# Reordering the start of the layer-1 MLP: operand preparation, early Strassen products and the first output products

A Trainium2 kernel in Tile, reviewed for correctness before it was run.

## The reference

~~~python
import jax, jax.numpy as jnp
from jax import lax
import numpy as np
D_MODEL = 1024
BATCH = 1
SEQ = 1024
DEPTH = 2
DEC_BATCH = 8
DEC_SEQ = 1
PAST_LEN = 8192
PAGE_SIZE = 128
N_MIXERS = 2
N_CONV_LAYERS = (DEPTH + 1) // 2
N_RWKV_LAYERS = DEPTH // 2
N_META = 16
CONV_WIDTH = 31
CONV_BUF = CONV_WIDTH - 1
HEAD_SIZE = 64
N_HEADS = D_MODEL // HEAD_SIZE
D_FF = 4 * D_MODEL
DECAY_LORA = 64
AAA_LORA = 64
GATE_LORA = 128
RMS_EPS = 1e-6
LN_EPS = 1e-5
GN_EPS = 64e-5
L2_EPS = 1e-12
kernel_name = "hybrid_conformer_conv_rwkv7_step"
def _rmsnorm(x, g):
    xf = x.astype(jnp.float32)
    y = xf * lax.rsqrt(jnp.mean(xf * xf, axis=-1, keepdims=True) + RMS_EPS)
    return (y * g.astype(jnp.float32)).astype(x.dtype)
def _conformer_conv(h, buf, w_pw1, b_pw1, w_dw, b_dw, ln_g, ln_b, w_pw2, b_pw2):
    u = h @ w_pw1 + b_pw1
    u = u[..., :D_MODEL] * jax.nn.sigmoid(u[..., D_MODEL:])
    full = jnp.concatenate([buf.astype(u.dtype), u], axis=1)
    c = lax.conv_general_dilated(
        full, w_dw[:, None, :].astype(full.dtype), window_strides=(1,), padding='VALID',
        dimension_numbers=('NWC', 'WIO', 'NWC'), feature_group_count=D_MODEL) + b_dw
    cf = c.astype(jnp.float32)
    mu = jnp.mean(cf, axis=-1, keepdims=True)
    var = jnp.mean(jnp.square(cf - mu), axis=-1, keepdims=True)
    cn = ((cf - mu) * lax.rsqrt(var + LN_EPS) * ln_g.astype(jnp.float32) + ln_b.astype(jnp.float32)).astype(h.dtype)
    out = jax.nn.silu(cn) @ w_pw2 + b_pw2
    return out, full[:, -CONV_BUF:]
def _wkv7_step(S, inp):
    r_t, w_t, k_t, v_t, kk_t, a_t = inp
    sa = jnp.einsum('bhvk,bhk->bhv', S, -kk_t)
    S = (S * w_t[:, :, None, :] + sa[..., None] * (kk_t * a_t)[:, :, None, :]
         + v_t[..., None] * k_t[:, :, None, :])
    y = jnp.einsum('bhvk,bhk->bhv', S, r_t)
    return S, y
def _rwkv7(h, shift_prev, S0, x_mix, w_r, w_k, w_v, w_o, w0, w1, w2, a0, a1, a2,
           g1, g2, k_k, k_a, r_k, gn_g, gn_b):
    B, T, _ = h.shape
    f32 = jnp.float32
    prev = jnp.concatenate([shift_prev[:, None, :].astype(h.dtype), h[:, :-1]], axis=1)
    xx = prev - h
    xr = h + xx * x_mix[0]
    xw = h + xx * x_mix[1]
    xk = h + xx * x_mix[2]
    xv = h + xx * x_mix[3]
    xa = h + xx * x_mix[4]
    xg = h + xx * x_mix[5]
    r = (xr @ w_r).astype(f32)
    k = (xk @ w_k).astype(f32)
    v = (xv @ w_v).astype(f32)
    w_log = -jax.nn.softplus(-(w0 + jnp.tanh(xw @ w1) @ w2).astype(f32)) - 0.5
    decay = jnp.exp(-jnp.exp(w_log))
    a = jax.nn.sigmoid((a0 + (xa @ a1) @ a2).astype(f32))
    g = jax.nn.sigmoid(xg @ g1) @ g2
    hs = (B, T, N_HEADS, HEAD_SIZE)
    kk = (k * k_k.astype(f32)).reshape(hs)
    kk = kk / jnp.maximum(jnp.sqrt(jnp.sum(kk * kk, axis=-1, keepdims=True)), L2_EPS)
    k = k * (1.0 + (a - 1.0) * k_a.astype(f32))
    r, k, v, decay, a = (t.reshape(hs) for t in (r, k, v, decay, a))
    xs = tuple(jnp.moveaxis(t, 1, 0) for t in (r, decay, k, v, kk, a))
    S_final, ys = lax.scan(_wkv7_step, S0.astype(f32), xs)
    y = jnp.moveaxis(ys, 0, 1)
    mu = jnp.mean(y, axis=-1, keepdims=True)
    var = jnp.mean(jnp.square(y - mu), axis=-1, keepdims=True)
    yn = ((y - mu) * lax.rsqrt(var + GN_EPS)).reshape(B, T, D_MODEL)
    yn = yn * gn_g.astype(f32) + gn_b.astype(f32)
    bonus = (jnp.sum(r * k * r_k.astype(f32), axis=-1, keepdims=True) * v).reshape(B, T, D_MODEL)
    out = ((yn + bonus).astype(h.dtype) * g) @ w_o
    return out, h[:, -1], S_final.astype(S0.dtype)
def _sqrelu_mlp(h, w_in, w_out):
    return jnp.square(jax.nn.relu(h @ w_in)) @ w_out
def _trunk(h, conv_bufs, shift_bufs, wkv_states, norm_mix, norm_mlp, norm_final,
           conv_params, rwkv_params, w_mlp_in, w_mlp_out):
    new_conv, new_shift, new_wkv = [], [], []
    for i in range(DEPTH):
        j = i // N_MIXERS
        hn = _rmsnorm(h, norm_mix[i])
        if i % N_MIXERS == 0:
            out, buf = _conformer_conv(hn, conv_bufs[j], *[p[j] for p in conv_params])
            new_conv.append(buf)
        else:
            out, sh, S = _rwkv7(hn, shift_bufs[j], wkv_states[j], *[p[j] for p in rwkv_params])
            new_shift.append(sh)
            new_wkv.append(S)
        h = h + out
        h = h + _sqrelu_mlp(_rmsnorm(h, norm_mlp[i]), w_mlp_in[i], w_mlp_out[i])
    return (_rmsnorm(h, norm_final), jnp.stack(new_conv, 0), jnp.stack(new_shift, 0),
            jnp.stack(new_wkv, 0))
def setup_inputs(seed: int = 0) -> dict:
    key = jax.random.key(seed)
    ks = iter(jax.random.split(key, 64))
    D = D_MODEL
    NC = N_CONV_LAYERS
    NR = N_RWKV_LAYERS
    def nrm(shape, scale):
        return jax.random.normal(next(ks), shape, jnp.float32) * scale
    def uni(shape, lo, hi):
        return jax.random.uniform(next(ks), shape, jnp.float32, lo, hi)
    return {
        "x_prompt": nrm((BATCH, SEQ, D), 1.0),
        "x_sample": nrm((DEC_BATCH, DEC_SEQ, D), 1.0),
        "state_conv": nrm((NC, DEC_BATCH, CONV_BUF, D), 0.5),
        "state_shift": nrm((NR, DEC_BATCH, D), 1.0),
        "state_wkv": nrm((NR, DEC_BATCH, N_HEADS, HEAD_SIZE, HEAD_SIZE), 0.3),
        "meta_tokens": nrm((N_META, D), 1.0),
        "norm_mix": 1.0 + nrm((DEPTH, D), 0.05),
        "norm_mlp": 1.0 + nrm((DEPTH, D), 0.05),
        "norm_final": 1.0 + nrm((D,), 0.05),
        "conv_w_pw1": nrm((NC, D, 2 * D), D ** -0.5),
        "conv_b_pw1": nrm((NC, 2 * D), 0.02),
        "conv_w_dw": nrm((NC, CONV_WIDTH, D), CONV_WIDTH ** -0.5),
        "conv_b_dw": nrm((NC, D), 0.02),
        "conv_ln_g": 1.0 + nrm((NC, D), 0.05),
        "conv_ln_b": nrm((NC, D), 0.02),
        "conv_w_pw2": nrm((NC, D, D), D ** -0.5),
        "conv_b_pw2": nrm((NC, D), 0.02),
        "rwkv_x_mix": uni((NR, 6, D), 0.0, 1.0),
        "rwkv_w_r": nrm((NR, D, D), D ** -0.5),
        "rwkv_w_k": nrm((NR, D, D), D ** -0.5),
        "rwkv_w_v": nrm((NR, D, D), D ** -0.5),
        "rwkv_w_o": nrm((NR, D, D), D ** -0.5),
        "rwkv_w0": uni((NR, D), -3.0, 1.0),
        "rwkv_w1": nrm((NR, D, DECAY_LORA), 0.5 * D ** -0.5),
        "rwkv_w2": nrm((NR, DECAY_LORA, D), 0.5 * DECAY_LORA ** -0.5),
        "rwkv_a0": nrm((NR, D), 0.1),
        "rwkv_a1": nrm((NR, D, AAA_LORA), 0.5 * D ** -0.5),
        "rwkv_a2": nrm((NR, AAA_LORA, D), 0.5 * AAA_LORA ** -0.5),
        "rwkv_g1": nrm((NR, D, GATE_LORA), D ** -0.5),
        "rwkv_g2": nrm((NR, GATE_LORA, D), GATE_LORA ** -0.5),
        "rwkv_k_k": 0.85 + nrm((NR, D), 0.05),
        "rwkv_k_a": 1.0 + nrm((NR, D), 0.05),
        "rwkv_r_k": nrm((NR, N_HEADS, HEAD_SIZE), 0.1),
        "rwkv_gn_g": 1.0 + nrm((NR, D), 0.05),
        "rwkv_gn_b": nrm((NR, D), 0.02),
        "w_mlp_in": nrm((DEPTH, D, D_FF), D ** -0.5),
        "w_mlp_out": nrm((DEPTH, D_FF, D), D_FF ** -0.5),
    }
def reference(x_prompt, x_sample, state_conv, state_shift, state_wkv, meta_tokens,
              norm_mix, norm_mlp, norm_final,
              conv_w_pw1, conv_b_pw1, conv_w_dw, conv_b_dw, conv_ln_g, conv_ln_b,
              conv_w_pw2, conv_b_pw2,
              rwkv_x_mix, rwkv_w_r, rwkv_w_k, rwkv_w_v, rwkv_w_o, rwkv_w0, rwkv_w1, rwkv_w2,
              rwkv_a0, rwkv_a1, rwkv_a2, rwkv_g1, rwkv_g2, rwkv_k_k, rwkv_k_a, rwkv_r_k,
              rwkv_gn_g, rwkv_gn_b,
              w_mlp_in, w_mlp_out):
    conv_params = (conv_w_pw1, conv_b_pw1, conv_w_dw, conv_b_dw, conv_ln_g, conv_ln_b,
                   conv_w_pw2, conv_b_pw2)
    rwkv_params = (rwkv_x_mix, rwkv_w_r, rwkv_w_k, rwkv_w_v, rwkv_w_o, rwkv_w0, rwkv_w1, rwkv_w2,
                   rwkv_a0, rwkv_a1, rwkv_a2, rwkv_g1, rwkv_g2, rwkv_k_k, rwkv_k_a, rwkv_r_k,
                   rwkv_gn_g, rwkv_gn_b)
    B = x_prompt.shape[0]
    dt = x_prompt.dtype
    meta = jnp.broadcast_to(meta_tokens[None].astype(dt), (B, N_META, D_MODEL))
    hp = jnp.concatenate([meta, x_prompt], axis=1)
    zero_conv = jnp.zeros((N_CONV_LAYERS, B, CONV_BUF, D_MODEL), dt)
    zero_shift = jnp.zeros((N_RWKV_LAYERS, B, D_MODEL), dt)
    zero_wkv = jnp.zeros((N_RWKV_LAYERS, B, N_HEADS, HEAD_SIZE, HEAD_SIZE), state_wkv.dtype)
    yp, conv_prompt, shift_prompt, wkv_prompt = _trunk(
        hp, zero_conv, zero_shift, zero_wkv, norm_mix, norm_mlp, norm_final,
        conv_params, rwkv_params, w_mlp_in, w_mlp_out)
    y_prompt = yp[:, N_META:]
    y_sample, conv_sample, shift_sample, wkv_sample = _trunk(
        x_sample, state_conv, state_shift, state_wkv, norm_mix, norm_mlp, norm_final,
        conv_params, rwkv_params, w_mlp_in, w_mlp_out)
    return (y_prompt, y_sample, conv_prompt, shift_prompt, wkv_prompt,
            conv_sample, shift_sample, wkv_sample)
_drawn_inputs = setup_inputs
def setup_inputs(seed=0):
    import zlib
    import numpy as np
    out = dict(_drawn_inputs(seed))
    spreads = {}
    factors = {'conv_b_pw1': 2.681, 'conv_ln_b': 3.063, 'rwkv_gn_g': 3.55, 'rwkv_gn_b': 8.0}
    for name, (base, spread) in spreads.items():
        noise = np.random.default_rng([zlib.crc32(name.encode()), seed]).standard_normal(out[name].shape)
        drawn = base * np.exp(spread * noise) if base else spread * noise
        out[name] = __import__('jax').numpy.asarray(drawn.astype(out[name].dtype))
    for name, factor in factors.items():
        out[name] = (out[name] * factor).astype(out[name].dtype)
    return out
~~~

## The kernel before

This version passed the check below.

Parts that the change does not touch are left out, as marked.

~~~python
from contextlib import ExitStack, nullcontext
from itertools import chain, cycle
import concourse.bass as bass
import concourse.tile as tile
from concourse import mybir
from concourse.masks import make_identity
F32 = mybir.dt.float32
F32R = mybir.dt.float32r
BF16 = mybir.dt.bfloat16
AF = mybir.ActivationFunctionType
ALU = mybir.AluOpType
AX = mybir.AxisListType
PSUM = bass.MemoryType.PSUM
P = 128
D = 1024
KT = D // P
DFF = 4096
META = 16
SEQ = 1024
DEC = 8
NP_TOK = META + SEQ
T = NP_TOK + DEC
CW = 31
CB = CW - 1
HS = 64
NCH = 1 + SEQ // HS
# ... lines 27 to 30 left out
CHUNKS = [(1, 4), (5, 4), (9, 4), (13, 4)]
N2 = 352
G2 = [(16, 328), (344, 352), (696, 352)]
DECAY_SCALE = 0.6065306597126334
RMS_EPS = 1e-6
LN_EPS = 1e-5
GN_EPS = 64e-5
L2_EPS = 1e-12
HALF = [slice(0, HS), slice(HS, P)]
def hybrid_step(tc, x_prompt, x_sample, state_conv, state_shift, state_wkv, meta_tokens,
# ... lines 41 to 50 left out
    with ctx:
        def pool(stack, name, bufs, **kw):
            return stack.enter_context(tc.tile_pool(name=name, bufs=bufs, reuse_waits="tile", **kw))
        consts = pool(ctx, "consts", 1)
        ident = consts.tile([P, P], F32, name="ident")
        make_identity(nc, ident)
        ones_d = consts.tile([P, P], F32, name="ones_d")
        nc.vector.memset(ones_d, 1.0 / D)
        eps_t = consts.tile([P, 4], F32, name="eps_t")
# ... lines 60 to 63 left out
        d_x2 = dram.tile([P, KT, G0[2][1]], F32, name="d_x2")
        d_h = dram.tile([P, KT, T], F32, name="d_h")
        d_hn = dram.tile([P, KT, T], F32, name="d_hn")
        d_ab = dram.tile([NCH, P, KT, 2, 2 * HS], F32, name="d_ab")
        d_v = dram.tile([NCH * HS, D], F32, name="d_v")
        d_bv = dram.tile([P, KT, T], F32, name="d_bv")
        d_g = dram.tile([P, KT, T], F32, name="d_g")
        d_y = dram.tile([DEC, D], F32, name="d_y")
        d_z = dram.tile([P, KT, T], F32, name="d_z")
        d_n = dram.tile([NCH, KT, P, 32], F32, name="d_n")
        d_p = dram.tile([NCH, KT, P, 32], F32, name="d_p")
        d_dec = dram.tile([6, DEC, D], F32, name="d_dec")
        d_lr = dram.tile([P, KT, 2, P], F32, name="d_lr")
# ... lines 77 to 102 left out
        pvec = consts.tile([P, ntile * P], F32, name="pvec")
# ... lines 104 to 112 left out
        def stat(name, tag, bufs, w=None):
            return cur["stat"].tile([P, w or cur["n"]], F32, name=name, tag=tag, bufs=bufs)
        def open_weights(stack, raw_bufs, bufs, tag):
# ... lines 116 to 118 left out
            cur["bufs"] = bufs
        kept_place = tc.keep_in_program_order
        def split(hi, lo, src, eng_lo):
            nc.scalar.copy(hi, src)
            return eng_lo.tensor_sub(lo, src, hi.bitcast(F32))
        def load_raw(src, shape, name):
            a, b = shape
            raw = cur["raw"].tile([P, 8 * P], F32, name=f"{name}_raw", tag="raw")
            nc.sync.dma_start(raw[:, :a * b].rearrange("p (a b) -> p a b", a=a), src)
            return raw
        def load_w(src, shape, name, eng_lo, tag="w", raw=None, keep=False):
# ... lines 130 to 134 left out
            else:
                nb = cur["bufs"][tag]
                hi = cur["wsp"].tile([P, 8 * P], F32R, name=f"{name}_hi", tag=tag + "h", bufs=nb)
                lo = cur["wsp"].tile([P, 8 * P], F32R, name=f"{name}_lo", tag=tag + "l", bufs=nb)
            cast = nc.scalar.copy(hi[:, :a * b], raw[:, :a * b])
            if keep:
                kept_place(cast)
            step = 2 * P if eng_lo is nc.gpsimd else a * b
            for c in range(0, a * b, step):
# ... lines 144 to 164 left out
        UK = KT // 2
        def bank(name, tag="mm"):
            return cur[tag].tile([P, 512], F32, name=name, tag=tag)
# ... lines 168 to 178 left out
        def unit(src, name, keep=False):
# ... lines 180 to 185 left out
            if keep:
                kept_place(cast)
            step = 2 * P // b
            for i in range(0, a, step):
# ... lines 190 to 193 left out
        def new_acts(pl, name, nmax):
            return [[pl.tile([P, nmax], F32R, name=f"{name}_{q}{k}", tag=f"act{q}{k}") for k in range(KT)] for q in "hl"]
        def new_act(pl, name, nmax, tag="act"):
            return (pl.tile([P, KT, nmax], F32R, name=f"{name}_h", tag=f"{tag}h"),
                    pl.tile([P, KT, nmax], F32R, name=f"{name}_l", tag=f"{tag}l"))
        def tt(name, tag):
            return cur["tmp"].tile([P, cur["n"]], F32, name=name, tag=tag)
# ... lines 201 to 280 left out
        MLP_POINTS = 6 * DFF // P
        MLP2_POINTS = 11 * DFF // P
        HP = 0
        HA = 0
        HR = 0
        def mlp(layer, groups, lag, eng_w, eng_h, fill=None, done=None):
# ... lines 287 to 296 left out
            def inp(j, w, group):
                gn, hv, n, ah, al, rs, hid_pool = group
                if j % 2 == 0:
                    hid[gn, j // 2] = [hid_pool.tile([P, 2, cur["wide"]], F32R, name=f"h{q}{layer}{gn}_{j}", tag=f"h{q}") for q in "hl"]
                hh, hl = hid[gn, j // 2]
                ps = dense(w, (ah, al), n, f"in{layer}_{j}_{gn}", fill)
                with tc.high_priority(offset=HR):
                    s = ps[:, :n]
                    nc.vector.scalar_tensor_tensor(s, s, 0.0, rs()[:, :n], op0=ALU.max, op1=ALU.mult)
                    nc.scalar.activation(s, s, AF.Square)
                    low = split(hh[:, j % 2, :n], hl[:, j % 2, :n], s, eng_h)
                    marks.setdefault(f"hl{gn}", []).append(low.ins)
            def out(b, i, w, group):
                gn, hv, n, ah, al, rs, hid_pool = group
                hh, hl = hid[gn, b]
                for m in range(4):
                    ps = bank(f"out{layer}_{b}_{gn}_{4 * i + m}")
                    for j in range(2):
                        mm3(ps[:, :n], [part[:, j, m * P:(m + 1) * P] for part in w], (hh[:, j, :n], hl[:, j, :n]), j == 0, j == 1)
                    with tc.high_priority(offset=HA):
                        total = nc.vector.tensor_add(hv[:, 4 * i + m, :], hv[:, 4 * i + m, :], ps[:, :n])
                    marks.setdefault(f"out{gn}", []).append(total.ins)
                    if fill:
                        fill()
            def outs(b):
                for i, w in enumerate(load_out(b)):
                    for group in groups:
                        out(b, i, w, group)
            last = nj - 1
            for j in range(last):
# ... lines 327 to 330 left out
                if b >= 0 and odd:
                    outs(b)
                if fill:
                    fill()
            left = range((last - lag) // 2, nj // 2 - 1)
            w = load_in(last)
            if left:
                for group in groups:
                    inp(last, w, group)
                for b in left:
                    outs(b)
            wo = list(load_out(nj // 2 - 1))
            for group in groups:
# ... lines 344 to 349 left out
        with ExitStack() as l0:
# ... lines 351 to 360 left out
            wdw = upool.tile([P, KT, CW], F32, name="wdw")
            u = [upool.tile([P, KT, CB + N0], F32, name=f"u{g}") for g in range(3)]
            udec = upool.tile([P, KT, DEC], F32, name="udec")
# ... lines 364 to 383 left out
            def load_x(pl, g):
                tiles = []
                for i, (c, w, parts) in enumerate(segments(g)):
                    xt = pl.tile([P, D], F32, name=f"xt{g}_{i}", tag="xt")
                    for r0, src in parts:
                        nc.sync.dma_start(xt[r0:r0 + src.shape[0], :], src)
                    junk = pl.tile([P, D], BF16, name=f"xj{g}_{i}", tag="xj", bufs=1)
# ... lines 391 to 399 left out
            def stage_vecs(i):
                st = cur["raw"].tile([P, D], F32, name=f"stg{i}", tag="raw")[:, :P]
# ... lines 402 to 410 left out
            def load_dw():
                wst = cur["raw"].tile([P, D], F32, name="wst", tag="raw")[:CW, :]
# ... lines 413 to 469 left out
            def conv(g):
                n, ug = prompt_of(g), u[g]
                for pair in range(0, KT, 2):
                    ms = (pair, pair + 1)
                    acc = {m: psc.tile([P, 512], F32, name=f"cv{g}_{m}", tag="cv") for m in ms}
# ... lines 475 to 492 left out
            def conv_dec(c, c_col):
                sd = [decp.tile([P, D], F32, name=f"sdec{i}", tag="st", bufs=2)[:4 * CB, :] for i in range(2)]
# ... lines 495 to 497 left out
                for m in range(KT):
                    win = decp.tile([P, DEC, CW], F32, name=f"win{m}", tag="win")
# ... lines 500 to 505 left out
                    nc.vector.tensor_mul(win, win, wdw[:, m:m + 1, :].broadcast_to([P, DEC, CW]))
                    kept_place(nc.sync.dma_start(o_conv_sample[0, m, 0:CB - 1, :], state_conv[0, m, 1:CB, :]))
                    rd = decp.tile([P, DEC], F32, name=f"rd{m}", tag="rd")
                    nc.vector.tensor_reduce(rd, win, axis=AX.X, op=ALU.add)
                    nc.scalar.activation(c[:, m, c_col:c_col + DEC], rd, AF.Identity, bias=vec("b_dw", m))
                    yield 1
            def conv_states():
                st = decp.tile([P, D], F32, name="cst", tag="st", bufs=2)
                sdn = decp.tile([P, D], F32, name="csd", tag="st", bufs=2)
# ... lines 515 to 530 left out
            MW = 6
            CV = 0
            CV0 = 0
            LN = 0
# ... lines 535 to 595 left out
            def post(g):
                c0, n = G0[g]
                if g == 2:
                    h[g] = residp[(g + 1) % 2].tile([P, KT, N0], F32, name=f"h0_{g}", tag="h")
# ... lines 600 to 619 left out
            with ExitStack() as s:
                TX = 32
                EARLY = 1
                xin = pool(s, "xin", 3)
                fill, rest = filler(8 * KT, ([ranked(CV0, conv(0)), ranked(CV0, ln_silu(0))], EARLY * (15 * KT // 2 + 2 + 2 * MW + KT)))
                for g in range(2):
                    h[g] = residp[(g + 1) % 2].tile([P, KT, N0], F32, name=f"h0_{g}", tag="h")
# ... lines 627 to 650 left out
                zt = xin.tile([P, D], F32, name="zt", tag="xt")[:, :KT * HS].rearrange("p (k t) -> p k t", k=KT)
# ... lines 652 to 656 left out
                own, prev = (xin.tile([P, D], F32, name=f"lr{s_}", tag="xt").rearrange("p (k c) -> p k c", k=KT) for s_ in "op")
# ... lines 658 to 675 left out
        m_ar = masks.tile([P, 2 * HS], F32, name="m_ar")
# ... lines 677 to 681 left out
        def block_ind(w, name, view):
            nb = P // w
            t = masks.tile([P, nb], F32, name=name)
# ... lines 685 to 688 left out
            q = masks.tile([P, v.shape[1]], F32, name=name + "q")
# ... lines 690 to 692 left out
        nmask = masks.tile([P, 32], F32, name="nmask")
# ... lines 694 to 706 left out
        NH = 2 * KT
        row = masks.tile([P, 32], F32, name="row")
# ... lines 709 to 717 left out
        half = masks.tile([P, 2 * KT], F32, name="half")
# ... lines 719 to 721 left out
        wc = masks.tile([P, KT, NCH], F32, name="wc")
        ddec = masks.tile([P, KT, 6, DEC], F32, name="ddec")
        negs = masks.tile([P, 2 * KT], F32, name="negs")
# ... lines 725 to 727 left out
        omka = masks.tile([P, KT], F32, name="omka")
# ... lines 729 to 733 left out
        hsum = lorap.tile([P, P], F32, name="hsum")
# ... lines 735 to 737 left out
        hsel = lorap.tile([P, 4 * KT + 2 * (KT - 1)], F32, name="hsel")
# ... lines 739 to 744 left out
        hspread = lorap.tile([P, NH, HS], F32R, name="hspread")
        nc.vector.tensor_copy(hspread, r_head.unsqueeze(2).broadcast_to([P, NH, HS]))
        pr = pool(ld, "pr", 1)
        lwa = lorap.tile([P, N1], F32, name="lwa")
        def second(parts, name):
            raw = lorap.tile([P, D], F32, name=name)
# ... lines 751 to 756 left out
        sst = cur["raw"].tile([P, D], F32, name="sst", tag="raw")
        nc.scalar.dma_start(sst[:DEC, :], state_shift[0])
        sps = lorap.tile([P, KT, DEC], F32, name="sps")
# ... lines 760 to 764 left out
        def shift_out(hx, npr):
            so = cur["raw"].tile([P, D], F32, name="so", tag="raw")
# ... lines 767 to 773 left out
        def prepare(g):
# ... lines 775 to 777 left out
            hx = hnp.tile([P, KT, 1 + N1], F32, name=nm("hx"), tag="hx")
# ... lines 779 to 784 left out
            xx = hnp.tile([P, KT, N1], F32, name=nm("xx"), tag="xx")
            def mix(i, k):
                t = mixp.tile([P, N1], F32, name=nm("mx", i, k), tag="mx")
# ... lines 788 to 824 left out
        def keys(g, fill):
# ... lines 826 to 836 left out
            for p in range(KT):
                yield
                ps = proj(next(wrkv), act, n, nm("k", p), fill)
                k_ = kept[g, p] = pr.tile([P, N1], F32, name=nm("st", p), tag="st", bufs=KT + 1)
# ... lines 841 to 843 left out
                sq = pr.tile([P, N1], F32, name=nm("sq", p), tag="rk", bufs=3)
# ... lines 845 to 848 left out
            r16, low = (lorap.tile([P, N1 // 4], F32, name=nm("r16" + q), tag="lf", bufs=2)[:, :w] for q in "fl")
            high = lorap.tile([P, N1 // 4], F32R, name=nm("r16h"), tag="lh")[:, :w]
            norm[g] = lorap.tile([P, N1], F32R, name=nm("r16"), tag="r16", bufs=2)[:, :n]
# ... lines 852 to 861 left out
        def mixer_in(g, tick):
# ... lines 863 to 867 left out
            smask = hnp.tile([P, N1], F32, name=nm("smask"), tag="smask")
# ... lines 869 to 876 left out
            HK = KT // 2
            def narrow_w(name, srcs):
                out = []
                for q, src in enumerate(srcs):
                    raw = wide.tile([P, 4 * P], F32, name=nm(name, q) + "_raw", tag="wide")
# ... lines 882 to 896 left out
            lg = lorap.tile([P, N1], F32, name=nm("lg"), tag="lg")
# ... lines 898 to 911 left out
            def t_(name, p, tag=None, bufs=1):
                return pr.tile([P, N1], F32, name=nm(name, p), tag=tag or name, bufs=bufs)
# ... lines 914 to 931 left out
            def finish(p, rk, ab, vv):
                def trace(fill):
# ... lines 934 to 941 left out
                    vt = pr.tile([P, 2, P], F32, name=nm("vt", p), tag="vt")
# ... lines 943 to 948 left out
                    if g == 0:
                        vm = pr.tile([P, 1, P], F32, name=nm("vm", p), tag="vm")
                        nc.scalar.copy(vm[:META, 0], pv_[:META, 2 * P:3 * P])
                        nc.scalar.dma_start(d_v[:META, fs_], vm[:META, 0])
                    n32 = pr.tile([P, 5, 32], F32, name=nm("n32", p), tag="n32")
# ... lines 954 to 988 left out
            for p in range(KT):
# ... lines 990 to 992 left out
                rk2 = pr.tile([P, 2, N1], F32, name=nm("rk2", p), tag="rk2", bufs=2)
# ... lines 994 to 1005 left out
                wa = pr.tile([P, 3, N1], F32, name=nm("wa", p), tag="wa", bufs=2)
# ... lines 1007 to 1012 left out
                for _ in range(3 if lumps and p else 1):
                    both()
                for pl, t, nb, sign in zip(pls, (cum, nav), ("w0", "a0"), (0.5, -0.5)):
                    nc.scalar.activation(t[:, :n], pl[:, :n], AF.Tanh, scale=0.5, bias=hvec(nb, p))
                    nc.scalar.activation(t[:, :n], t[:, :n], AF.Copy, scale=sign, bias=sign)
# ... lines 1018 to 1031 left out
                ex = pr.tile([P, 5, HS + 1], F32, name=nm("ex", p), tag="ex")
# ... lines 1033 to 1047 left out
                ab = pr.tile([P, 5, 4, HS], F32, name=nm("ab", p), tag="ab", bufs=2)
# ... lines 1049 to 1082 left out
        for name, shape in (("sv", [P, KT, 2, HS]), ("uv", [P, KT, 2, HS])):
            st[name] = wk.tile(shape, F32, name=name)
        for q in range(2):
            nc.gpsimd.memset(st["sv"][HALF[q], :, q, :], 0.0)
        xas = [wk.tile([P, KT, 2, P], F32, name=f"xa{i}") for i in range(2)]
# ... lines 1088 to 1090 left out
        def inverses(c, n):
            B = n * 32
            blocks = lambda d: d[c:c + n].rearrange("c k (e s) t -> (c k e) s t", s=32)
            ni = wk.tile([P, 32, 32], F32, name=f"ni{c}", tag="ni")[:B]
# ... lines 1095 to 1103 left out
            for j in range(top - 2, 0, -1):
                wd = top - 1 - j
                o = aside if aside is not None else wk.tile([P, 256], F32, name=f"tt{c}_{j}", tag="tt")[:B]
# ... lines 1107 to 1117 left out
        RW = [4.0, 2.4, 3.12, 5.0, 5.0, 1.28, 3.12, 0.8, 3.0]
        w_ = lambda shape, name, c, tag=None, bufs=1: wk.tile(shape, F32, name=f"{name}{c}", tag=tag or name, bufs=bufs)
        n_ = lambda shape, name, c, tag=None, bufs=1: wn.tile(shape, F32, name=f"{name}{c}", tag=tag or name, bufs=bufs)
        kv = lambda t: t.rearrange("p (k v) -> p k v", k=KT)
        flat = lambda t: t.rearrange("p k t -> p (k t)")
        Q = [slice(32 * i, 32 * i + 32) for i in range(4)]
        chunks = {}
        def front(c):
# ... lines 1126 to 1136 left out
            x32 = w_([P, KT, 32], "x32", c)
            kept_place(nc.vector.transpose(flat(x32), flat(p32)))
            mask = lambda x: m_ar[:, x].unsqueeze(1).broadcast_to([P, 4, HS])
            for j in range(0, KT, 4):
# ... lines 1141 to 1164 left out
        HOLD = 8
# ... lines 1166 to 1265 left out
        CHUNK_WAIT = sum(RW)
# ... lines 1267 to 1269 left out
        RC = 0
        RE = 0
        NG = 0
        FN = 0
        PP = 0
# ... lines 1275 to 1290 left out
        def decode_step():
            with ExitStack() as s:
# ... lines 1293 to 1302 left out
                dq = dk.tile([P, 6, HS], F32, name="dq")
                nc.scalar.dma_start(dq, d_dec.rearrange("i b (h c) -> (b h) i c", c=HS))
                yield 12
                sa = dk.tile([P, HS], F32, name="sa")
                yd = dk.tile([P, HS], F32, name="yd")
                HV = HS // 16
# ... lines 1309 to 1311 left out
                for hv in range(HS // HV):
                    vs = slice(hv * HV, (hv + 1) * HV)
                    S = rows(dk.tile([P, HV * HS], F32, name=f"Sdec{hv}", tag="S", bufs=2))
# ... lines 1315 to 1331 left out
        def norm_gate():
            KH = KT // 2
            fm = lambda t, n: t[:, :KH * n].rearrange("p (k t) -> p k t", k=KH)
            def stats(y, n, name):
# ... lines 1336 to 1341 left out
                yield 1
                kept_place(nc.scalar.activation(sq[:n], y[:n], AF.Square))
                yield 1
                kept_place(nc.vector.tensor_reduce(ms[:n, 1], sq[:n].rearrange("t (h v) -> t h v", v=HS), axis=AX.X, op=ALU.add))
                yield 1
                kept_place(nc.scalar.activation(ms[:n, 1], ms[:n, 1], AF.Sqrt, scale=1.0 / HS, bias=eps_t[:n, 2:3]))
                yield 1
                kept_place(nc.vector.reciprocal(ms[:n, 1], ms[:n, 1]))
                nc.vector.tensor_mul(yv, yv, over(1))
            def load_rest(hf, lo, n):
                two = [n_([P, KH * P], tag, f"{lo}_{hf}", bufs=b) for tag, b in (("ebv", 1), ("egt", 2))]
                for t, src in zip(two, (d_bv, d_g)):
                    nc.sync.dma_start(fm(t, n), src[:, hf * KH:(hf + 1) * KH, lo:lo + n])
                return two
            def gated(pt, hf, lo, n, bv, gt):
                z = n_([P, KH * P], "ez", f"{lo}_{hf}", "eq")
                yield 0.5
                for k in range(KH):
                    p = hf * KH + k
                    kept_place(nc.scalar.activation(z[:, k * n:(k + 1) * n], pt[:, k * n:(k + 1) * n], AF.Identity, scale=vec("gn_g", p), bias=vec("gn_b", p)))
                w = KH * n
                yield 1
                kept_place(nc.vector.tensor_add(bv[:, :w], z[:, :w], bv[:, :w]))
                nc.vector.tensor_mul(gt[:, :w], bv[:, :w], gt[:, :w])
                yield 1
                kept_place(nc.sync.dma_start(d_z[:, hf * KH:(hf + 1) * KH, lo:lo + n], fm(gt, n)))
            for c in range(1, NCH, 2):
                for i in range(2):
# ... lines 1370 to 1416 left out
        PACE = [0, 1.4, 1.3, 2.4]
# ... lines 1418 to 1437 left out
        with ExitStack() as l1:
# ... lines 1439 to 1445 left out
            def slot(name):
                i = cur["ring"][cur["turn"] % len(cur["ring"])]
                cur["turn"] += 1
                return [rings[i].tile([P, 8 * P], F32R, name=f"{name}_{q}", tag="w" + q, bufs=(4, 1)[i]) for q in ("hi", "lo")]
            cur["slot"] = slot
            hl = {}
            NGA, FA, FB, INV = 180, 1.5, 40, 24
            def load_h(g, residp, wide):
                lo, n = G2[g]
                hl[g] = residp.tile([P, KT, wide], F32, name=f"h1_{g}", tag="h")
                nc.sync.dma_start(hl[g][:, :, :n], d_h[:, :, lo:lo + n])
            def load_z(g, actp, after=lambda: None):
                lo, n = G2[g]
                z = new_acts(actp, f"z{g}", cur["wide"])
                per = 8 * P // n
                for p in range(0, KT, per):
                    t = cur["raw"].tile([P, 8 * P], F32, name=f"zr{g}{p}", tag="raw")
# ... lines 1463 to 1473 left out
            def wo_product(g, m, w, z, fill, add):
                n = G2[g][1]
                h1 = hl[g]
                ps = dense(w, z, n, f"oo{g}_{m}", fill)
                nc.vector.tensor_add(h1[:, m, :n], h1[:, m, :n], ps[:, :n])
# ... lines 1479 to 1488 left out
            def final(g, two="w"):
                lo, n = G2[g]
                hv = hl[g][:, :, :n]
                accs = mean_parts(hv, n, f"f{g}", True)
                yield 3
# ... lines 1494 to 1513 left out
                for j, i in enumerate(starts):
# ... lines 1515 to 1517 left out
                    ot = cur["raw"].tile([P, D], F32, name=f"ot{g}_{i}", tag="raw")
# ... lines 1519 to 1538 left out
            def sums_of(g, tag=None):
                n = G2[g][1]
                return square_sums(n, f"m1{g}", lambda k: cur["tmp"].tile([P, cur["n"]], F32, name=f"sq{g}_{k}", tag="t2")[:, :n],
                                   (nc.gpsimd, nc.vector), tag=tag)
            def group(g, actp, hidp, sums):
                n = G2[g][1]
                hv = hl[g][:, :, :n]
                return (g, hv, n, *mlp_in(actp, hv, n, 1, f"m1{g}", sums), hidp)
            DL, DN, NL = 74, 96, 16
# ... lines 1548 to 1570 left out
            G, HID = (2, 1), {1: hidp, 2: hidp2}
            n = wide
            hi_lo = {}
            norm2_of = [HID[g].tile([P, 2, wide], F32, name=f"n2_{g}{q}", tag=f"h{q}") for g in (1, 2) for q in "hl"]
            norm1_of = [combp.tile([P, wide], F32, name=f"n1_{i}", tag=f"t4_{i}") for i in range(KT)]
            spare = [("ey", 3), ("eq", 1), ("ebv", 1), ("egt", 2)]
            five = [wn.tile([P, KT * HS], F32R, name=f"t1_{tag}{i}", tag=tag, bufs=b)[:, :n] for tag, b in spare for i in range(b)]
            five += [combp.tile([P, wide], F32R, name="t1_7")]
            hi_lo["5"] = hi_lo["b"] = (five[:UK], five[UK:])
            f32_of = {1: [t[:, :n] for t in norm1_of], 2: [t[:, j, :n] for t in norm2_of for j in range(2)]}
            def normed(g, sums):
# ... lines 1582 to 1584 left out
                nc.vector.reciprocal(ps[:, :n], rs[:, :n])
                return lambda k: nc.vector.scalar_tensor_tensor(f32_of[g][k], hl[g][:, k, :n], vec("norm_mlp", KT + k), ps[:, :n],
                                                                op0=ALU.mult, op1=ALU.mult)
            def parted(q, k, src, eng):
# ... lines 1589 to 1604 left out
            LEAD = 3
# ... lines 1606 to 1627 left out
                    if m >= LEAD:
                        wo_product(2, m - LEAD, ws.pop(m - LEAD), zs[2], fills[2], adds[2][0])
                for _ in rest:
                    pass
            sums = adds[2][1]
            cur["ring"] = (0,)
            lps.close()
            for tag, bufs in (("mm", 3), ("x", 1), ("V", 2), ("Z", 1), ("X", 1)):
                cur[tag] = pool(l1, f"pair{tag}", bufs, space=PSUM)
            def first_half(sums):
                norm2 = normed(2, sums)
                acts = new_acts(actp2, "b1", wide)
                hi_lo["1"], hi_lo["2"] = ([t[i * UK:(i + 1) * UK] for t in acts] for i in range(2))
                six = residp.tile([P, KT, wide], F32R, name="t2", tag="h")
                hi_lo["6"] = [[six[:, i * UK + k, :] for k in range(UK)] for i in range(2)]
                hi_lo["4"] = ([], [])
                a, b = f32_of[1], f32_of[2]
                def sub(d, x, y):
                    kept_place(nc.vector.tensor_sub(d, x, y))
                behind = []
                for k in range(KT):
                    kept_place(norm2(k))
                    i = k // UK
                    hi, lo = (t[k % UK] for t in hi_lo["12"[i]])
                    nc.scalar.copy(hi, b[k])
                    if k:
                        behind.pop()()
                    behind.append(lambda hi=hi, lo=lo, k=k: kept_place(nc.vector.tensor_sub(lo, b[k], hi.bitcast(F32))))
                yield
                for k in range(UK):
                    sub(a[k], a[k], b[k])
                    sub(a[UK + k], a[UK + k], a[k])
                    hi, lo = (t[k] for t in hi_lo["6"])
                    nc.scalar.copy(hi, a[UK + k])
                    behind.pop()()
                    behind.append(lambda hi=hi, lo=lo, k=k: kept_place(nc.vector.tensor_sub(lo, a[UK + k], hi.bitcast(F32))))
                behind.pop()()
                yield
                for k in range(UK):
                    kept_place(parted("5", k, a[k], nc.vector))
                for k in range(UK):
                    sub(b[UK + k], b[UK + k], a[UK + k])
                    for i in range(2):
                        hi_lo["4"][i].append(combp.tile([P, wide], F32R, name=f"t4_{i}{k}", tag=f"t4_{i * UK + k}"))
                    kept_place(parted("4", k, b[UK + k], nc.vector))
                yield
            w_in, w_out = w_mlp_in[1], w_mlp_out[1]
            NS = DFF // (2 * P)
            raws, sums_w, held, hid = {}, {}, {}, {}
            spare = [rings[1].tile([P, 8 * P], F32, name=f"sw{q}", tag="w" + q) for q in ("hi", "lo")]
            spare = [t[:, i * UK * P:(i + 1) * UK * P] for t in spare for i in range(2)]
            spare.append(combp.tile([P, UK * P], F32, name="sw"))
            mixed = cycle([t.rearrange("p (k c) -> p k c", k=UK) for t in spare])
            def weight_sums(s):
                pin = kept_place if s == 2 else lambda ins: ins
                raws[s] = [blocks_of(load_raw(col_src(w_in, 2 * s + i), (KT, P), f"wi1_{2 * s + i}")) for i in range(2)]
                (a11, a12), (a21, a22) = ((r[:, :UK], r[:, UK:]) for r in raws[s])
                s4, s1, s2 = (next(mixed) for _ in range(3))
                pin(nc.vector.tensor_add(s1, a21, a22))
                pin(nc.vector.tensor_sub(a21, a11, a21))
                pin(nc.vector.tensor_sub(s2, s1, a11))
                pin(nc.vector.tensor_sub(s4, a12, s2))
                sums_w[s] = {"1": a11, "2": a12, "3": s4, "4": a22, "5": s1, "6": s2, "7": a21}
            def weight(s, q):
                if s not in raws:
                    weight_sums(s)
                return unit(sums_w[s][q], f"wi1_{s}_{q}", s == 1 and q in "654")
            def evict(s, i, g, c):
                if (g, s) not in hid:
                    hid[g, s] = [HID[g].tile([P, 2, wide], F32R, name=f"h{q}1{g}_{s}", tag=f"h{q}") for q in "hl"]
                hh, hl_ = hid[g, s]
                low = split(hh[:, i, :n], hl_[:, i, :n], c, nc.vector)
                if s == 0 and g == G[0]:
                    kept_place(low)
            def squared(c):
                nc.scalar.activation(c, c, AF.Relu)
                nc.scalar.activation(c, c, AF.Square)
            def snap(name, ps, tags=None):
                t = (stat(name, *tags) if tags else tt(name, "t2"))[:, :n]
                nc.scalar.copy(t, ps)
                return t
            def landed(s, q, early):
                ps = held[s, bank_of(q, early)]
                if q in "17" or early and q == "3":
                    tags = {"7": ("acc0", 1), "3": ("acc1", 1)}.get(q) if early else None
                    held[s, {"1": "m1", "7": "z1", "3": "y3"}[q]] = snap(f"s{q}_{s}", ps, tags)
                    return
                if q == "6":
                    held[s, "u2"] = snap(f"s{q}_{s}", ps)
                    return
                g, i = {"2": (0, 0), "4": (0, 1), "5": (1, 1), "3": (1, 0)}[q]
                if q == "3":
                    squared(ps)
                    evict(s, i, G[g], ps)
                    return
                c = tt(f"c{s}_{q}", "t1")[:, :n] if q == "5" else ps
                total = nc.vector.tensor_add(c, ps, held.pop((s, {"2": "m1", "4": "u2", "5": "z1"}[q])))
                if s == 1 and q == "2":
                    kept_place(total)
                squared(c)
                evict(s, i, G[g], c)
                if (s, "y3") in held and q == "5":
                    nc.vector.tensor_add(ps, ps, held.pop((s, "y3")))
                    squared(ps)
                    evict(s, 0, G[1], ps)
            def bank_of(q, early):
                return "Y" if early and q == "3" else {"2": "X", "7": "Z", "4": "Z"}.get(q, "V")
            def product(q, s, early=False):
                w = ahead.pop((s, q), None) or weight(s, q)
                tag = bank_of(q, early)
                first = tag == "Y" or q in "127"
                if first:
                    held[s, tag] = bank(f"{tag}{s}", "mm" if tag == "Y" else tag)[:, :n]
                for k in range(UK):
                    mm3(held[s, tag], block_of([w], k), [t[k][:, :n] for t in hi_lo[q]], first and k == 0, k == UK - 1, not first)
                landed(s, q, early)
            def plain_weights(s):
                both = [blocks_of(load_raw(col_src(w_in, 2 * s + i), (KT, P), f"wi1_{2 * s + i}")) for i in range(2)]
                ws = [[None, None], [None, None]]
                for h in range(2):
                    for i in range(2):
                        ws[i][h] = unit(both[i][:, h * UK:(h + 1) * UK], f"wi1_{s}_{i}{h}")
                return ws
            def plain(s, g, ws, parts, amid=None):
                ps = [bank(f"plain{s}_{g}{i}")[:, :n] for i in range(2)]
                for k in range(KT):
                    if k == 3 and amid:
                        amid()
                    for i in range(2):
                        mm3(ps[i], block_of(ws[i], k), [t[k % UK][:, :n] for t in hi_lo[parts[k // UK]]], k == 0, k == KT - 1)
                for i in range(2):
                    squared(ps[i])
                    evict(s, i, g, ps[i])
            def out_weight(s, u):
                if (s, u // 2) not in raws:
                    src = w_out[2 * s * P:(2 * s + 2) * P, u * 2 * P:(u + 2) * 2 * P].rearrange("(j p) c -> p j c", p=P)
                    raws[s, u // 2] = load_raw(src, (2, 4 * P), f"wo1_{s}_{u // 2}").rearrange("p (a b) -> p a b", a=2)
                return unit(raws[s, u // 2][:, :, u % 2 * 2 * P:(u % 2 + 1) * 2 * P], f"wo1_{s}_{u}")
            def out(s, m, g, w):
                hh, hl_ = hid[g, s]
                ps = bank(f"out1_{s}_{g}_{m}")
                for j in range(2):
                    c = slice(m % 2 * P, (m % 2 + 1) * P)
                    mm3(ps[:, :n], [part[:, j, c] for part in w], (hh[:, j, :n], hl_[:, j, :n]), j == 0, j == 1)
                nc.vector.tensor_add(hl[g][:, m, :n], hl[g][:, m, :n], ps[:, :n])
            def outs(s, groups=G):
                for u in range(KT // 2):
                    w = out_weight(s, u)
                    for g in groups:
                        for m in (2 * u, 2 * u + 1):
                            out(s, m, g, w)
                            yield
            def take(it, count):
                for _ in range(count):
                    next(it, None)
            ORDER, LAST = "1762543", "1276453"
            MID, END = (0, 2, 3, 3, 3, 3, 2), (0, 0, 2, 4, 5, 5, 0)
            with in_order():
                ws = plain_weights(0)
                ahead = {(1, q): weight(1, q) for q in "7312"}
                made = first_half(sums)
                plain(0, G[1], ws, "b3", lambda: next(made))
                next(made)
                for q in "73":
                    product(q, 1, True)
                plain(0, G[0], ws, "12")
                product("1", 1)
                next(made)
                product("2", 1)
                pend = outs(0, G[::-1])
                for q, o in zip("654", (6, 5, 3)):
                    take(pend, o)
                    if q == "6":
                        weight_sums(2)
                    if q == "4":
                        ahead.update({(2, p): weight(2, p) for p in "17"})
                    product(q, 1)
                take(pend, 2 * KT)
                pend = outs(1)
                for s in range(2, NS - 1):
                    for q, o in zip(ORDER, MID):
                        product(q, s)
                        take(pend, o)
                    take(pend, 2 * KT)
                    pend = outs(s)
                s = NS - 1
                ws = []
                for q, o in zip(LAST, END):
                    if q == "3":
                        take(pend, 2 * KT)
                        ws = [out_weight(s, u) for u in range(KT // 2)]
                        for m in range(5):
                            out(s, m, G[0], ws[m // 2])
                    product(q, s)
                    take(pend, o)
                for m in range(5, KT):
                    out(s, m, G[0], ws[m // 2])
                fill, rest = filler(KT, ([final(G[0], "mm")], 8))
                for m in range(KT):
                    out(s, m, G[1], ws[m // 2])
                    fill()
            for it in (rest, final(G[1], "V")):
                for _ in it:
                    pass
_INS = ['x_prompt', 'x_sample', 'state_conv', 'state_shift', 'state_wkv', 'meta_tokens',
        'norm_mix', 'norm_mlp', 'norm_final', 'conv_w_pw1', 'conv_b_pw1', 'conv_w_dw', 'conv_b_dw',
        'conv_ln_g', 'conv_ln_b', 'conv_w_pw2', 'conv_b_pw2', 'rwkv_x_mix', 'rwkv_w_r', 'rwkv_w_k',
        'rwkv_w_v', 'rwkv_w_o', 'rwkv_w0', 'rwkv_w1', 'rwkv_w2', 'rwkv_a0', 'rwkv_a1', 'rwkv_a2',
        'rwkv_g1', 'rwkv_g2', 'rwkv_k_k', 'rwkv_k_a', 'rwkv_r_k', 'rwkv_gn_g', 'rwkv_gn_b',
        'w_mlp_in', 'w_mlp_out']
_OUTS = [((1, 1024, 1024), 'float32'), ((8, 1, 1024), 'float32'), ((1, 1, 30, 1024), 'float32'),
         ((1, 1, 1024), 'float32'), ((1, 1, 16, 64, 64), 'float32'), ((1, 8, 30, 1024), 'float32'),
         ((1, 8, 1024), 'float32'), ((1, 8, 16, 64, 64), 'float32')]
def kernel(**inputs):
    import numpy as _np
    import concourse.bacc as _bacc
    from concourse.bass_utils import run_bass_kernel_spmd as _run
    nc = _bacc.Bacc("TRN2", target_bir_lowering=False, num_devices=1)
    arrays, args = {}, []
    for name in _INS:
        a = _np.ascontiguousarray(inputs[name])
        arrays[f"in_{name}_dram"] = a
        args.append(nc.dram_tensor(f"in_{name}_dram", a.shape, mybir.dt.from_np(a.dtype), kind="ExternalInput").ap())
    for i, (shape, dtype) in enumerate(_OUTS):
        dt = mybir.dt.from_np(_np.dtype(dtype))
        args.append(nc.dram_tensor(f"out_{i}_dram", shape, dt, kind="ExternalOutput").ap())
    with tile.TileContext(nc, schedule_with_timeline_sim=True) as tc:
        hybrid_step(tc, *args)
    r = _run(nc, [arrays], core_ids=[0])
    return tuple(r.results[0][f"out_{i}_dram"] for i in range(len(_OUTS)))
~~~

## The change

The layer-1 MLP opens with two plain products for slice 0, with products 7 and 3 of slice 1 between them, then runs the rest of slice 1 as a seven-product Strassen-Winograd scheme while the vector engine still prepares operands 4 and 5. The change traces products 1 and 2 and the first output product of slice 0 ahead of that last preparation step. It also pins the first output sum in program order, so that the vector engine drains those PSUM banks before it starts the long run of subtractions. The number of output products in front of product 6 stays at six, now taken as one plus five.

~~~diff
--- before.py
+++ after.py
@@ -1768,9 +1768,11 @@
                 ps = bank(f"out1_{s}_{g}_{m}")
                 for j in range(2):
                     c = slice(m % 2 * P, (m % 2 + 1) * P)
                     mm3(ps[:, :n], [part[:, j, c] for part in w], (hh[:, j, :n], hl_[:, j, :n]), j == 0, j == 1)
-                nc.vector.tensor_add(hl[g][:, m, :n], hl[g][:, m, :n], ps[:, :n])
+                total = nc.vector.tensor_add(hl[g][:, m, :n], hl[g][:, m, :n], ps[:, :n])
+                if (s, m, g) == (0, 0, G[1]):
+                    kept_place(total)
             def outs(s, groups=G):
                 for u in range(KT // 2):
                     w = out_weight(s, u)
                     for g in groups:
@@ -1790,13 +1792,14 @@
                 next(made)
                 for q in "73":
                     product(q, 1, True)
                 plain(0, G[0], ws, "12")
-                product("1", 1)
+                for q in "12":
+                    product(q, 1)
+                pend = outs(0, G[::-1])
+                take(pend, 1)
                 next(made)
-                product("2", 1)
-                pend = outs(0, G[::-1])
-                for q, o in zip("654", (6, 5, 3)):
+                for q, o in zip("654", (5, 5, 3)):
                     take(pend, o)
                     if q == "6":
                         weight_sums(2)
                     if q == "4":
~~~

## The check

The check is the build for the chip, then a run in the instruction-level simulator with its race detector on. The run must end, and the outputs must be finite and agree with the reference within bounds. The ways it can end:

A. it passes
B. a data race: two accesses to the same memory (SBUF, PSUM or DRAM) that nothing orders, a PSUM bank conflict among them
C. a semaphore race: a wait that different increments can meet, or an increment or clear that is not ordered with a wait and can change what the wait sees
D. deadlock or hang: instructions wait on each other for ever, whether the build finds the cycle, the simulator stops, or the run times out
E. NaN or inf turns up in an output or on the way
F. wrong values: finite, but they differ from the reference by more than the check allows
G. a read of memory that was never written or still holds another tile's data, or an access out of bounds
H. the build refuses the kernel: no space, an operand or instruction that the hardware rules do not allow, or a check of the builder such as low-precision accumulation
I. the chip stops the program with an error

## The review, before the run

**Order on each engine.** The third step of `first_half` issues no matmul, so PE order is unchanged: plain(0), product 1, product 2, six outputs, product 6. Weight units are also requested in the same order: `wo1_0_0`, `wo1_0_1`, then weight 6. Raw loads follow suit. The pinned vector order was third step of `made`, product 2's `total`, `weight_sums(2)`. It is now product 2's `total`, the sum of `out(0, 0, 1)`, third step of `made`, `weight_sums(2)`.

**Least trusted: the `h` slots of `HID[2]`.** `norm2_of` puts `b[4..7]` in one hi and one lo tile of `HID[2]`, and `hid[2, 0]` takes the second slot. Product 2's `evict(1, 0, G[0])` first writes `hid[2, 1]`, the third tile of the tag. The old trace read `b[4..7]` for the last time before that write. The new trace does so afterwards, in `sub(b[UK + k], b[UK + k], a[UK + k])` and `parted("4", ...)`.

The pool's `bufs` is not shown. Steady state needs two slots, because `pend` lags one slice, so assume two. Then `hid[2, 1]` waits for the release of `norm2_of`, hence for the third step of `made`. A deadlock needs that step to wait for `hid[2, 1]` in turn, so each of its waits is followed here:
- Pinned behind product 2's `total`: this adds into bank X and the tile `m1`, and touches no hidden tile.
- Pinned behind the sum of `out(0, 0, 1)`: its matmuls read `hid[1, 0]`, not `hid[2, 1]`. They also need weight unit `wo1_0_0` and an `mm` bank.
- That weight slot becomes free after early product 3, which is earlier on PE. Of three `mm` banks, plain(0, G[0]) uses two and early product 3 one. All are drained by evictions into `hid[2, 0]` or a snapshot into `acc1`.
- `five` is rewritten after plain(0, G[1]) read it as `"b"`. The `t4_*` tiles replace `a[k]` and `a[UK + k]` after their last reads, as before.

The eviction's own `split` is unpinned for s = 1, so later ready work may pass it. A cycle would arise only if a pinned instruction had to follow every earlier vector instruction. The existing pins on `low` for slice 0 and on product 2's `total`, and the new one, would all be redundant under that meaning. They make sense only if order is held among pinned instructions. `in_order` is not shown. The explicit pins inside it on vector and scalar work indicate that it does not already order those engines.

**PSUM.** Bank X is held longer when the eviction waits. Its next user is product 2 of slice 2, after the third step. Product 6 adds to the V bank opened by product 1; product 4 adds to the Z bank opened by product 7. No other group opens in those banks between. Each output of n ≤ 352 fp32 fits in a bank of 512.

**Operands.** Products 1 and 2 read `hi_lo["1"]` and `hi_lo["2"]`, complete by the end of the second step. Product 6 reads tiles from the second. Products 5 and 4 come after the third, so `hi_lo["4"]` is filled before use. `next(made)` still runs three times against three yields.

**Counts.** Takes were 6, 5, 3 and are 1 + 5, 5, 3; the final `take(pend, 2 * KT)` drains the rest. `outs(0, G[::-1])` starts with group 1, so the condition `(0, 0, G[1])` matches exactly the output taken early.

**Races and semaphores.** All tiles go through Tile's dependency tracking, and the change adds no manual semaphore. The slot wait orders reuse of the `b` bytes, so neither a race nor a stale read follows.

**Numerics.** Every sum has the same operands in the same order, per element. No shape, dtype or allocation size changes.

Chances: A 87%, B 2%, C 0.5%, D 7%, E 0.5%, F 1%, G 1%, H 0.5%, I 0.5%.
Forecast: A.

## The result

The version deadlocked.

~~~text
DeadlockException: Deadlock detected!
Tile hh12_1_25202 (needed by I-25204, InstTensorCopy from kernel.py::122) is waiting for a slot of tag 'hh' of pool 'hidp2' (bufs=2); all of that tag's slots are held by hh12_0_25163, n2_2h_24108.
Tile wi1_2_6_hi_25518 (needed by I-25520, InstTensorCopy from kernel.py::185) is waiting for a slot of tag 'whi' of pool 'wspf' (bufs=4); all of that tag's slots are held by wi1_1_4_hi_25429, wi1_1_5_hi_25364, wi1_1_6_hi_25300, wi1_2_1_hi_25421.
Tile wi1_7_raw_25753 (needed by I-25754, InstDMACopy from kernel.py::127) is waiting for a slot of tag 'raw' of pool 'wrawd' (bufs=5); all of that tag's slots are held by wi1_4_raw_25292, wi1_5_raw_25294, wi1_6_raw_25751, wo1_1_0_raw_25497, wo1_1_1_raw_25636.
If the tiles on a line above must be live at the same time, raise bufs= for their tag or give some of them another tag.
  line 1857, in kernel: with tile.TileContext(nc, schedule_with_timeline_sim=True) as tc:
~~~

## The repair

A later version passed the same check. Against the failing version:

~~~diff
--- before.py
+++ after.py
@@ -1726,26 +1726,28 @@
                     kept_place(total)
                 squared(c)
                 evict(s, i, G[g], c)
                 if (s, "y3") in held and q == "5":
                     nc.vector.tensor_add(ps, ps, held.pop((s, "y3")))
                     squared(ps)
                     evict(s, 0, G[1], ps)
             def bank_of(q, early):
                 return "Y" if early and q == "3" else {"2": "X", "7": "Z", "4": "Z"}.get(q, "V")
-            def product(q, s, early=False):
+            def product(q, s, early=False, land=None):
                 w = ahead.pop((s, q), None) or weight(s, q)
                 tag = bank_of(q, early)
                 first = tag == "Y" or q in "127"
                 if first:
                     held[s, tag] = bank(f"{tag}{s}", "mm" if tag == "Y" else tag)[:, :n]
                 for k in range(UK):
                     mm3(held[s, tag], block_of([w], k), [t[k][:, :n] for t in hi_lo[q]], first and k == 0, k == UK - 1, not first)
+                if land:
+                    land()
                 landed(s, q, early)
             def plain_weights(s):
                 both = [blocks_of(load_raw(col_src(w_in, 2 * s + i), (KT, P), f"wi1_{2 * s + i}")) for i in range(2)]
                 ws = [[None, None], [None, None]]
                 for h in range(2):
                     for i in range(2):
                         ws[i][h] = unit(both[i][:, h * UK:(h + 1) * UK], f"wi1_{s}_{i}{h}")
                 return ws
             def plain(s, g, ws, parts, amid=None):
@@ -1787,23 +1789,21 @@
             with in_order():
                 ws = plain_weights(0)
                 ahead = {(1, q): weight(1, q) for q in "7312"}
                 made = first_half(sums)
                 plain(0, G[1], ws, "b3", lambda: next(made))
                 next(made)
                 for q in "73":
                     product(q, 1, True)
                 plain(0, G[0], ws, "12")
-                for q in "12":
-                    product(q, 1)
+                product("1", 1)
                 pend = outs(0, G[::-1])
-                take(pend, 1)
-                next(made)
+                product("2", 1, land=lambda: (take(pend, 1), next(made)))
                 for q, o in zip("654", (5, 5, 3)):
                     take(pend, o)
                     if q == "6":
                         weight_sums(2)
                     if q == "4":
                         ahead.update({(2, p): weight(2, p) for p in "17"})
                     product(q, 1)
                 take(pend, 2 * KT)
                 pend = outs(1)
~~~

## Which parts matter

Each of these was run through the same check:

- only the part of the repair at lines 1735 to 1735 (from `def product(q, s, early=False):`) of the failing version: deadlocked, as before
- the repair without its part at lines 1743 to 1743 (from `landed(s, q, early)`) of the failing version: was refused by the build ("IndexError: list index out of range /   line 1856, in kernel: hybrid_step(tc, *args) /   line 1805, in hybrid_step: product(q, 1)")
- the repair without its part at lines 1796 to 1800 (from `for q in "12":`) of the failing version: deadlocked, as before

## Why

**The fault.** The change moved the tracing of an eviction ahead of the last readers of the tile whose slot it needs.

In the failing version the code order is `for q in "12": product(q, 1)`, then `take(pend, 1)`, then the third `next(made)`. Product 2 lands with `evict(s, i, G[g], c)`, where `G[0]` is 2 and `s` is 1. That creates `hid[2, 1]`, whose hi half is `hh12_1`. Its first write is `nc.scalar.copy(hi, src)` in `split`, the waiter I-25204 on line 122.

The tag `hh` of `hidp2` has two slots, and the tool names both holders. Both were first written earlier in the code, and both have their last readers later:

- `n2_2h` comes from `norm2_of`. Four tiles with two columns each make it `b[4]` and `b[5]`. They are last read in the third step of `first_half`, by `sub(b[UK + k], b[UK + k], a[UK + k])` and `parted("4", ...)`. That step is traced after the waiter.
- `hh12_0` is `hid[2, 0]`, read by all the group-2 outputs of slice 0. The last of them are traced in `take(pend, 2 * KT)`, behind products 5 and 4. Those products need operands 5 and 4, which the third step makes.

With matmuls in code order, `hh12_1` can therefore only get the slot of `n2_2h`, and that becomes free only when the third step has read it. The deadlock says the third step did not get that far. It must therefore wait, directly or through other work, on the eviction. The printed code shows no operand that makes this link, so an order constraint is the likely one.

**The edge back.** The tool does not name it. The printed code offers a likely chain on the vector engine. The eviction's low-part subtraction comes first, then the pinned `kept_place(total)` of `out(0, 0, 1)`, then the third step's pinned subtractions. If a pinned instruction may not pass the work in front of it, this closes the loop. The bodies of `in_order`, `parted` and part of `unit` are left out, so order on another engine is not excluded.

The other two message lines look like consequences. Slots of `whi` are held by tiles named for products 6, 5 and 4 of slice 1 and product 1 of slice 2. Products 5 and 4 need the third step; whether product 6 had run is not shown. Slots of `raw` hold `wi1_4_raw` and `wi1_5_raw`, the inputs of `weight_sums(2)`.

**The repair.** Product 2 is now called with `land=lambda: (take(pend, 1), next(made))`, and `product` calls `land()` after the matmuls and before `landed`. The matmul order is that of the failing version. Only the evacuation and eviction move, behind the third step. All readers of `n2_2h` now precede the next writer of its slot. That is a cure: no slot count was raised and no check silenced.

**The runs of parts.** The new signature alone deadlocked. The repair without its call-site lines deadlocked too, so the call order decides. Without `land()` the build stopped with an IndexError. The third step is then never traced, so `hi_lo["4"]` stays empty when product 4 indexes it. That run says nothing about the cycle.

**Not to blame on their own.** The pin on the output sum and the counts 5, 5, 3 remain in the passing repair. Creating `pend` earlier changes nothing by itself, since a generator does nothing until stepped.

**Not settled.** No run shows the failing order without the new pin. Nor was a third slot for `hh` and `hl` tried: not run, and whether it fits is unknown.

## On a chip

This version never reaches a chip: the exception is raised while the kernel is built, at `with tile.TileContext(nc, schedule_with_timeline_sim=True) as tc:`. The cycle is over slots and order during scheduling, so there is no finished program that could do harm; this rests on the tool message.

## The review in hindsight

The review found the dangerous half: "`hid[2, 1]` waits for the release of `norm2_of`, hence for the third step of `made`". It also assumed the right slot count, two.

It went wrong when closing the other half: "A cycle would arise only if a pinned instruction had to follow every earlier vector instruction. The existing pins [...] would all be redundant under that meaning." This guessed a scheduler rule from the style of the code. The claimed redundancy was never worked out. A pin that holds an instruction behind earlier unpinned work can be quite useful. The same guess set `in_order` aside, although its body is not shown.

The review rightly took the second slot to give no way out, but did not say why: `hh12_0` stays in use until outputs traced behind products 5 and 4, which need the third step.

The printed code showed enough to raise the estimate. The passing version traced every reader of `norm2_of` before the eviction that reuses its slot, and the change reversed that inside `with in_order():`, with pinned work on both sides. Under an unknown ordering rule that called for much more than 7% on D.

## What to carry to other kernels

When a change moves work across a point where a tile of a full tag is first written, list the holders of that tag's slots and check that the last readers of at least one are traced before that write. If they come after it, nothing may keep them behind the write, and pins or in-order regions whose rule is not visible should be counted as keeping them there. Matmuls can be moved early without their eviction if the PSUM bank they write can stay held until then, which needs the same check: here the repair kept the matmul order and traced only the landing later.
